# A change to a kernel

A Trainium2 kernel in Tile. Each change is traced through the code before it is run; then its result is given, and at the end why.

## The inputs

From the reference program:

~~~python
D_MODEL = 1024
BATCH = 1
SEQ = 2048
DEPTH = 1
DEC_BATCH = 8
DEC_SEQ = 16
PAST_LEN = 256
CHUNK = 64
N_PREV_CHUNKS = 8
ATT_PAST = N_PREV_CHUNKS * CHUNK
BAND = ATT_PAST + CHUNK
D_MIX = D_MODEL
D_ATT = D_MIX // 2
ATT_HEADS = 8
ATT_HEAD_DIM = D_ATT // ATT_HEADS
D_CONV = D_MIX - D_ATT
CONV_WIDTH = 31
REL_CLIP = 128
N_MEM = 256
MEM_HEADS = 4
MEM_HEAD_DIM = D_MODEL // MEM_HEADS
D_FF = -(-8 * D_MODEL // (3 * 256)) * 256
D_IN = 3 * D_ATT + 2 * D_CONV
EPS = 1e-6
NEG_INF = -1e30
kernel_name = "hybrid_streaming_encoder_step"
_drawn_inputs = setup_inputs
def setup_inputs(seed: int = 0) -> dict:
    key = jax.random.key(seed)
    ks = iter(jax.random.split(key, 40))
    f32 = jnp.float32
    nrm = lambda shape, s: jax.random.normal(next(ks), shape, f32) * s
    gain = lambda shape: 1.0 + nrm(shape, 0.02)
    R = min(ATT_PAST, PAST_LEN)
    return {
        "x_prompt": nrm((BATCH, SEQ, D_MODEL), 1.0),
        "x_sample": nrm((DEC_BATCH, DEC_SEQ, D_MODEL), 1.0),
        "cache_att_k": nrm((DEPTH, DEC_BATCH, R, ATT_HEADS, ATT_HEAD_DIM), 1.0),
        "cache_att_v": nrm((DEPTH, DEC_BATCH, R, ATT_HEADS, ATT_HEAD_DIM), 1.0),
        "cache_conv": nrm((DEPTH, DEC_BATCH, CONV_WIDTH - 1, D_CONV), 0.5),
        "cache_mem_k": nrm((DEPTH, DEC_BATCH, N_MEM, MEM_HEADS, MEM_HEAD_DIM), 1.0),
        "cache_mem_v": nrm((DEPTH, DEC_BATCH, N_MEM, MEM_HEADS, MEM_HEAD_DIM), 1.0),
        "mem_prompt": nrm((BATCH, N_MEM, D_MODEL), 1.0),
        "g_mix_pre": gain((DEPTH, D_MODEL)),
        "g_mix_post": gain((DEPTH, D_MODEL)),
        "w_in": nrm((DEPTH, D_MODEL, D_IN), D_MODEL ** -0.5),
        "rel_bias": nrm((DEPTH, ATT_HEADS, 2 * REL_CLIP + 1), 0.1),
        "conv_w": nrm((DEPTH, CONV_WIDTH, D_CONV), CONV_WIDTH ** -0.5),
        "conv_b": nrm((DEPTH, D_CONV), 0.01),
        "cln_g": gain((DEPTH, D_CONV)),
        "cln_b": nrm((DEPTH, D_CONV), 0.01),
        "w_out": nrm((DEPTH, D_MIX, D_MODEL), D_MIX ** -0.5),
        "g_mem_pre": gain((DEPTH, D_MODEL)),
        "g_mem_post": gain((DEPTH, D_MODEL)),
        "g_mem_kv": gain((DEPTH, D_MODEL)),
        "w_mq": nrm((DEPTH, D_MODEL, D_MODEL), D_MODEL ** -0.5),
        "w_mk": nrm((DEPTH, D_MODEL, D_MODEL), D_MODEL ** -0.5),
        "w_mv": nrm((DEPTH, D_MODEL, D_MODEL), D_MODEL ** -0.5),
        "w_mo": nrm((DEPTH, D_MODEL, D_MODEL), D_MODEL ** -0.5),
        "g_ffn_pre": gain((DEPTH, D_MODEL)),
        "g_ffn_post": gain((DEPTH, D_MODEL)),
        "w_gate": nrm((DEPTH, D_MODEL, D_FF), D_MODEL ** -0.5),
        "w_up": nrm((DEPTH, D_MODEL, D_FF), D_MODEL ** -0.5),
        "w_down": nrm((DEPTH, D_FF, D_MODEL), D_FF ** -0.5),
    }
def setup_inputs(seed=0):
    import zlib
    import numpy as np
    out = dict(_drawn_inputs(seed))
    spreads = {}
    factors = {'g_mix_pre': 2.788,
     'g_mix_post': 3.61,
     'rel_bias': 5.07,
     'conv_b': 3.786,
     'cln_g': 3.196,
     'cln_b': 6.872,
     'g_mem_pre': 4.542,
     'g_mem_post': 13.574,
     'g_mem_kv': 2.837,
     'g_ffn_pre': 11.198,
     'g_ffn_post': 22.425}
    for name, (base, spread) in spreads.items():
        noise = np.random.default_rng([zlib.crc32(name.encode()), seed]).standard_normal(out[name].shape)
        drawn = base * np.exp(spread * noise) if base else spread * noise
        out[name] = __import__('jax').numpy.asarray(drawn.astype(out[name].dtype))
    for name, factor in factors.items():
        out[name] = (out[name] * factor).astype(out[name].dtype)
    return out
~~~

## The kernel

This version passes the check below. Parts that the changes do not touch are left out, as marked.

~~~python
from contextlib import ExitStack
from itertools import islice
import concourse.bass as bass
import concourse.tile as tile
from concourse import mybir
from concourse.masks import make_identity
F32 = mybir.dt.float32
F32R = mybir.dt.float32r
BF16 = mybir.dt.bfloat16
AF = mybir.ActivationFunctionType
ALU = mybir.AluOpType
AX = mybir.AxisListType
PSUM = bass.MemoryType.PSUM
DRAM = bass.MemoryType.DRAM
P = 128
D = 1024
KC = D // P
NPT = 16
S_TILE = 16
H = 8
DH = 64
MH = 4
NM = 256
# ... lines 24 to 27 left out
DEC_S = 16
PAST = 256
EPS = 1e-6
NEG = -1e30
# ... lines 32 to 36 left out
SLAST = NPT * (H - 1) + 4
# ... lines 38 to 42 left out
GROUPS = [[[0, 1, 2], [3, 4, 5]], [[6, 7, 8], [9, 10, 11]], [[12, 13, 14], [15, S_TILE]]]
# ... lines 44 to 66 left out
class Region:
    def __init__(self):
        self.tags = {}
    def lay(self, arena, start, *entries):
        off = int(start * 256)
        for tag, kb, bufs in entries:
            step = -(-int(kb * 256) // 8) * 8
            self.tags[tag] = [[arena.find(off + i * step) for i in range(bufs)], step, 0]
            off += step * bufs
        return self
    def at(self, tag, kb, *places):
        self.tags[tag] = [[arena.find(int(o * 256)) for arena, offs in places for o in offs], int(kb * 256), 0]
        return self
    def tile(self, shape, dt, tag):
        entry = self.tags[tag]
        places, step, i = entry
        entry[2] = i + 1
        words = 1
        for d in shape[1:]:
            words *= d
        if dt == BF16:
            words //= 2
        assert words <= step, (tag, words, step)
        arena, off = places[i % len(places)]
        assert off + words <= arena.ap.shape[1], (tag, off, words)
        ap = arena.ap[:shape[0], off:off + words]
        if dt != arena.ap.dtype:
            ap = ap.bitcast(dt)
        if len(shape) > 2:
            names = "abcde"[:len(shape) - 1]
            ap = ap.rearrange("p (%s) -> p %s" % (" ".join(names), " ".join(names)),
                              **{c: d for c, d in zip(names[1:], shape[2:])})
        return ap
# ... lines 100 to 106 left out
class Build:
# ... lines 108 to 128 left out
    def early(self, ctx):
        phases = self.phases
        inner = ctx.enter_context(ExitStack())
        fa, fb = self.fa, self.fb = self.flex(ctx, (8192, F32)), self.flex(inner, (4096, F32))
        sbF, sbR, ps = self.sbF, self.sbR, self.ps
        self.w = Region().lay(sbF, 0, ("wf", 4, 3)).lay(sbR, 72, ("wh", 4, 4), ("wl", 4, 4))
# ... lines 135 to 151 stand in the diff
            self.phase_proj()
        if "att" not in phases:
            return
        self.kept = Region().lay(sbF, 0, ("attT", 32, 1), ("sums", 0.5, 1), ("attS", 2, 1))
        self.attT = self.t(self.kept, [P, 4, NPT * P], F32, "attT")
        self.sums = self.t(self.kept, [P, NPT, H], F32, "sums")
# ... lines 158 to 162 left out
    def nm(self, s):
        self.n += 1
        return f"{s}_{self.n}"
# ... lines 166 to 171 left out
    def t(self, pool, shape, dt, tag, bufs=None):
        if isinstance(pool, Region):
            return pool.tile(shape, dt, tag)
        kw = {} if bufs is None else {"bufs": bufs}
        return pool.tile(shape, dt, tag=tag, name=self.nm(tag), **kw)
# ... lines 177 to 180 left out
    def setup(self):
# ... lines 182 to 185 left out
        sb, ps = enter("sb"), enter("ps", space=PSUM)
        self.sbF = Arena(sb.tile([P, 13120], F32, tag="f", name="sbf"))
        sbr = Arena(sb.tile([P, 22528], F32R, tag="r", name="sbr"))
        self.xctx = ExitStack()
        sx = self.xctx.enter_context(self.tc.tile_pool(name=self.nm("sx"), bufs=1))
        self.sbR = Joined(sbr, Arena(sx.tile([P, 5120], F32R, tag="x", name="sbx")))
        self.ps = Arena(ps.tile([P, 4096], F32, tag="p", name="psb"))
# ... lines 193 to 198 left out
        self.qs = [self.dram(f"qs{i}", [2, P, NPT * P]) for i in range(4)]
        self.ks = [self.dram(f"ks{i}", [2, P, NPT * P]) for i in range(4)]
        self.vs = [self.dram(f"vs{i}", [P, 4, NPT, P]) for i in range(2)]
        self.cs = [self.dram(f"cs{i}", [P, 4 * P]) for i in range(NPT + 1)]
        self.x1 = [self.dram(f"x1_{i}", [P, D]) for i in range(NPT + 1)]
        self.x2 = [self.dram(f"x2_{i}", [P, D]) for i in range(NPT + 1)]
# ... lines 205 to 207 left out
    def bias_tables(self, pool):
        nc, A = self.nc, self.A
        fb = self.t(pool, [H, 768], F32, "fb")
        rv = self.t(pool, [H, 256], F32, "rv")
        nc.sync.dma_start(rv[:, :], A["rel_rev"])
        nc.vector.memset(fb[:, :511], 0.0)
        nc.vector.tensor_scalar(fb[:, :511], fb[:, :511], rv[:, 0:1], None, ALU.add)
        nc.vector.tensor_copy(fb[:, 511:767], rv[:, :])
        fd = self.t(self.dpool, [H, 768], F32, "fd")
        nc.sync.dma_start(fd[:, :767], fb[:, :767])
        yield
        toep = self.t(self.dpool, [H, P, 5 * P], F32, "toep")
        f0 = fd[0, :]
        nc.gpsimd.dma_start(toep[:, :, :], bass.AP(f0.tensor, f0.offset + 127, [[768, H], [-1, P], [1, 5 * P]]))
        self.toep = [toep[h] for h in range(H)]
    def rows(self, name, t):
        A = self.A
# ... lines 225 to 227 left out
    def wload(self, src, hi=None, lo=None):
# ... lines 229 to 239 left out
        nc.tensor.matmul(ps, lh, rh, start=start, stop=False, **kw)
        nc.tensor.matmul(ps, lh, rl, start=False, stop=False, **kw)
        nc.tensor.matmul(ps, ll, rh, start=False, stop=stop, **kw)
    def mm3h(self, y, lh, ll, rh, rl, start, stop):
        nc = self.nc
        for x, (l, r) in enumerate(((lh, rh), (lh, rl), (ll, rh))):
# ... lines 246 to 268 left out
        ps = self.t(pspool, [P, KC, P], F32, tag)
# ... lines 270 to 273 left out
    def prenorm_halves(self, pool, pspool, xt, gbc, hi, lo):
# ... lines 275 to 277 left out
        for k0 in range(0, KC, 4):
# ... lines 279 to 281 left out
            sl = slice(k0, k0 + 4)
            nc.scalar.copy(hi[:, sl, :], ps[:, :, :])
            nc.vector.tensor_tensor(lo[:, sl, :], ps[:, :, :], hi[:, sl, :].bitcast(F32), ALU.subtract)
    def postnorm(self, pool, y, xt, gbc, dst, dma=None, bufs=2):
# ... lines 286 to 290 left out
        nc.gpsimd.dma_start(dst, o[:, :])
    def finish(self, pool, y, xt, gbc, dst, parts, engine):
        nc = self.nc
        cols = [slice(x * D // parts, (x + 1) * D // parts) for x in range(parts)]
# ... lines 295 to 297 left out
        for x, c in enumerate(cols):
            nc.scalar.activation(junk[:, c], y[:, c], AF.Square, accum_out=ss[:, x:x + 1])
            engine.tensor_tensor(yg[:, c], y[:, c], gbc[:, c], ALU.mult)
# ... lines 301 to 303 left out
        for c in cols:
            nc.vector.scalar_tensor_tensor(xt[:, c], yg[:, c], r[:, :], xt[:, c], ALU.mult, ALU.add)
            nc.sync.dma_start(dst[:, c], xt[:, c])
# ... lines 307 to 310 left out
    def phase_mem(self):
        nc, A = self.nc, self.A
        fa, fb = self.fa, self.fb
        pool = (Region().lay(self.sbF, 26, ("xt", 4, 2), ("gbc", 4, 1), ("yf", 1, 3), ("fb", 3, 1), ("rv", 1, 1))
                .lay(self.sbF, 24, ("junk", 2, 1)).lay(fb, 0, ("f1o", 8, 2))
                .lay(fa, 0, ("f2o", 8, 2), ("ot", 4, 2), ("ss", 0.03125, 6), ("rstd", 0.03125, 6))
                .lay(self.sbR, 24, ("mh", 8, 1), ("ml", 8, 1), ("yh", 8, 2), ("yl", 8, 2)))
# ... lines 318 to 331 left out
        for which, wn, on in ((0, "w_mk", "new_mem_k_prompt"), (1, "w_mv", "new_mem_v_prompt")):
# ... lines 333 to 335 left out
            ot = [self.t(pool, [P, D], F32, "ot", 2) for _ in range(2)]
# ... lines 337 to 343 left out
            for j in range(KC):
                wh, wl = self.wload(A[wn][j])
                ps = self.t(ps_mm, [P, 512], F32, "mm")
                for k in range(KC):
                    c = slice(k * P, (k + 1) * P)
# ... lines 349 to 360 left out
            if which == 0:
                for h in range(MH):
                    ws = [self.wload(A["w_mqT"][2 * h + c]) for c in range(2)]
                    fo = self.t(pool, [P, KC, NM], F32, "f1o", 2)
                    for ic in range(KC):
                        ps = self.t(ps_mm, [P, 512], F32, "mm")
                        cc = slice(ic * P, (ic + 1) * P)
# ... lines 368 to 373 left out
            else:
                for h in range(MH):
                    ws = [self.wload(A["w_mo"][2 * h + c]) for c in range(2)]
                    fo = self.t(pool, [P, 2, D], F32, "f2o", 2)
                    for kb in range(2):
                        for o in range(2):
                            ps = self.t(ps_mm, [P, 512], F32, "mm")
                            oc = slice(o * 512, (o + 1) * 512)
                            kk = slice(kb * P, (kb + 1) * P)
# ... lines 383 to 387 left out
        for _ in tables:
            pass
    def phase_proj(self):
        nc, A = self.nc, self.A
# ... lines 392 to 398 stand in the diff
        cvec = self.t(pool, [P, 3, 4], F32, "cvec", 1)
        nc.sync.dma_start(cvec[:, 0, :], A["conv_b"])
        nc.sync.dma_start(cvec[:, 1, :], A["cln_g"])
        nc.sync.dma_start(cvec[:, 2, :], A["cln_b"])
        nc.vector.tensor_scalar(cwt[:, :, :], cwt[:, :, :], 0.5, None, ALU.mult)
        half = self.t(pool, [P, 2, 4], F32, "half", 1)
        nc.vector.tensor_scalar(half[:, :, :], cvec[:, 1:3, :], 0.5, None, ALU.mult)
        us = self.t(pool, [P, 4, DEC_B, HALO + DEC_S], F32, "us")
        def conv_halo():
            for i in range(2):
                cc = self.t(pool, [P, D], F32, "xt", 2)
                nc.sync.dma_start(cc[:120, :512], A["cache_conv"][i * 120:(i + 1) * 120, :])
                pt = self.t(ps_tr, [P, 4, P], F32, "tr")
                for j in range(4):
                    nc.tensor.transpose(pt[:, j, :120], cc[:120, j * P:(j + 1) * P], self.ident[:120, :120])
                for j in range(4):
# ... lines 415 to 422 stand in the diff
                nc.sync.dma_start(xt[:, :], self.rows("x", t))
                self.prenorm_halves(pool, ps_tr, xt, gbc, hh[:, :, i * P:(i + 1) * P], hl[:, :, i * P:(i + 1) * P])
            return hh, hl, len(sub) * P, sum(1 for t in sub if t != S_TILE) * P
        def project(blk, hsub):
            hh, hl, n, _ = hsub
            wh, wl = blk
            ps = self.t(ps_mm, [P, 512], F32, "mm")
            for k in range(KC):
                c = slice(k * P, (k + 1) * P)
                self.mm3(ps[:, :n], wh[:, c], wl[:, c], hh[:, k, :n], hl[:, k, :n], k == 0, k == KC - 1)
            return ps
        self.nsub = 0
# ... lines 435 to 446 left out
        def tick():
            for x, q in enumerate((vq, pq)):
# ... lines 449 to 459 left out
        def conv_pool(o, src, j, shape):
            nc.scalar.activation(o, src(0), AF.Identity, scale=cwt[:, j, 0:1], bias=cvec[:, 0, j:j + 1])
            for w in range(1, CW):
                yield
                tmp = self.t(pool, [P, 6 * P], F32, "ctmp", 2)
# ... lines 465 to 467 left out
        def conv_norm(t, cts, off):
# ... lines 469 to 484 left out
            for j in range(4):
                nc.scalar.activation(z[:, j, :], pz[:, j, :], AF.Identity, scale=half[:, 0, j:j + 1],
                                     bias=half[:, 1, j:j + 1])
# ... lines 488 to 499 left out
        def pairs(tiles, cts, first=0):
            norms = [conv_norm(t, cts, (first + x) * P) for x, t in enumerate(tiles)]
# ... lines 502 to 506 left out
        for gi, subs in enumerate(GROUPS):
            last = gi == len(GROUPS) - 1
            tiles = [t for s in subs for t in s]
            npr = sum(1 for t in tiles if t != S_TILE)
# ... lines 511 to 516 stand in the diff
                ut = self.t(pool, [P, HALO + 6 * P], F32, "ut", 6)
                if gi == 0:
                    nc.gpsimd.memset(ut[:, :HALO], 0.0)
                else:
                    nc.gpsimd.tensor_copy(ut[:, :HALO], prev_u[0][j][:, prev_u[1]:prev_u[1] + HALO])
# ... lines 522 to 525 left out
                for hsub in hs:
                    _, _, n, npc = hsub
# ... lines 528 to 533 left out
                    nc.vector.scalar_tensor_tensor(ut[:, HALO + off:HALO + off + npc], sg[:, :npc], 1.0, pv[:, :npc],
                                                   ALU.add, ALU.mult)
                    if npc < n:
                        nc.vector.scalar_tensor_tensor(us[:, j, :, HALO:],
                                                       sg[:, npc:n].rearrange("p (s w) -> p s w", w=DEC_S), 1.0,
                                                       pv[:, npc:n].rearrange("p (s w) -> p s w", w=DEC_S),
                                                       ALU.add, ALU.mult)
                    off += npc
# ... lines 542 to 544 left out
                if j < 3 or last:
# ... lines 546 to 550 left out
                if npr < len(tiles):
# ... lines 552 to 555 left out
            x_ = "x" if last else ""
            if last:
                vq += pairs(tiles[:-1], cts)
            for cg in range(2):
                wv = [self.wload(A["w_v"][cg, kh]) for kh in range(2)]
                for hsub, sub in zip(hs, subs):
                    hh, hl, _, _ = hsub
                    for i, t in enumerate(sub):
                        ps = self.t(ps_mm, [P, 512], F32, "mm")
                        tc_ = slice(i * P, (i + 1) * P)
                        for k in range(KC):
                            wh, wl = wv[k // 4]
                            c = slice((k % 4) * 256, (k % 4 + 1) * 256)
                            self.mm3(ps[:, :256], hh[:, k, tc_], hl[:, k, tc_], wh[:, c], wl[:, c], k == 0, k == KC - 1)
                        tick()
                        if t >= 12:
                            vo = self.t(pool, [P, 256], F32, "vo")
                            nc.scalar.copy(vo[:, :], ps[:, :256])
                            if t == S_TILE:
                                nc.sync.dma_start(self.vsamp[:, cg * 256:(cg + 1) * 256], vo[:, :])
                                nc.sync.dma_start(
                                    A["new_att_v_sample"][:, PAST - DEC_S:, cg * 256:(cg + 1) * 256], vo[:, :])
                            else:
                                nc.sync.dma_start(
                                    A["new_att_v_prompt"][(t - 12) * P:(t - 11) * P, cg * 256:(cg + 1) * 256], vo[:, :])
                        if t != S_TILE:
                            vv = self.t(pool, [P, 4, P], F32R, "vv", 2)
                            src = ps[:, :256].rearrange("p (h d) -> p h d", d=DH)
                            nc.scalar.copy(vv[:, :, :DH], src)
                            nc.vector.tensor_tensor(vv[:, :, DH:], src, vv[:, :, :DH].bitcast(F32), ALU.subtract)
                            nc.sync.dma_start(self.vs[cg][:, :, t, :], vv[:, :, :].bitcast(F32))
            if not last:
                nxt = [norm_sub(GROUPS[gi + 1][0])]
            if last:
# ... lines 590 to 596 left out
                for j in range(4):
                    uc = self.t(pool, [P, P], F32, "kx" + x_, 2)
# ... lines 599 to 602 left out
                nc.sync.dma_start(A["new_conv_sample"][:, HALO - DEC_S:, :],
                                  un[:, :, :].rearrange("p a b -> p (a b)"))
            def qk(which, j, blk, x):
                hsub, sub = hs[x], subs[x]
                dst = self.qs[j] if which == 0 else self.ks[j]
# ... lines 608 to 615 stand in the diff
                    nc.vector.scalar_tensor_tensor(sl[:, :npc], ps[:, :npc], 0.125,
                                                   sh[:, :npc].bitcast(F32), ALU.mult, ALU.subtract)
                    if npc < n:
                        nc.scalar.activation(self.qsamp[:, j, :], ps[:, npc:n], AF.Copy, scale=0.125)
                else:
                    nc.scalar.copy(sh[:, :npc], ps[:, :npc])
                    nc.vector.tensor_tensor(sl[:, :npc], ps[:, :npc], sh[:, :npc].bitcast(F32), ALU.subtract)
                    if npc < n:
                        nc.scalar.copy(self.ksamp[:, j, :], ps[:, npc:n])
                    for i, t in enumerate(sub):
                        if t < 12:
                            continue
                        kx = self.t(pool, [P, P], F32, "kx" + x_, 2)
                        nc.scalar.copy(kx[:, :], ps[:, i * P:(i + 1) * P])
                        pt = self.t(ps_tr, [P, 4, P], F32, "tr")
                        nc.tensor.transpose(pt[:, 0, :], kx[:, :], self.ident[:, :])
                        if j == 0:
                            kos[t] = self.t(pool, [P, 512], F32, "ko")
                        nc.scalar.copy(kos[t][:, j * P:(j + 1) * P], pt[:, 0, :])
                        if j < 3:
                            continue
                        if t == S_TILE:
# ... lines 638 to 650 stand in the diff
                    qk(w, 3, blks[w], x)
                if x == 0 and not last:
                    nxt.append(norm_sub(GROUPS[gi + 1][1]))
            if not last:
                vq += pq
                pq.clear()
                vq += pairs(tiles, cts)
            while pq:
                pump(pq, 1)
            if last:
                vq += pairs(tiles[-1:], cts, len(tiles) - 1)
        while vq:
# ... lines 663 to 682 stand in the diff
            nc.vector.tensor_tensor_reduce(out=z[:, :w], in0=ps, in1=bias, scale=-1.0, scalar=3e38,
                                           op0=ALU.add, op1=ALU.min, accum_out=nmx[:, :])
            nc.scalar.activation(z[:, :w], z[:, :w], AF.Exp, bias=nmx[:, :], scale=-1.0, accum_out=sm)
            return z
        def sample(s):
            kc = self.t(pool, [P, 2, 512], F32, "kc", 2)
            nc.sync.dma_start(kc[:, :, :], A["cache_att_k"][s].rearrange("(b p) d -> p b d", p=P))
            vc = self.t(pool, [P, 2, 512], F32, "vc", 2)
            nc.sync.dma_start(vc[:, :, :], A["cache_att_v"][s].rearrange("(b p) d -> p b d", p=P))
            vn = self.t(pool, [DEC_S, 512], F32, "vn", 2)
            nc.sync.dma_start(vn[:, :], self.vsamp[s * DEC_S:(s + 1) * DEC_S, :])
            yield
            kt = self.t(pool, [P, 4, PAST + DEC_S], F32, "kt", 1)
            for c2 in range(0, 4, 2):
                pt = self.t(ps_t, [P, 2, 2, P], F32, "t")
                for c in range(2):
                    for b in range(2):
                        cc = slice((c2 + c) * P, (c2 + c + 1) * P)
                        nc.tensor.transpose(pt[:, c, b, :], kc[:, b, cc], self.ident[:, :])
                nc.scalar.copy(kt[:, c2:c2 + 2, :PAST].rearrange("p c (b k) -> p c b k", k=P), pt[:, :, :, :])
                yield
            nc.gpsimd.tensor_copy(kt[:, :, PAST:], self.ksamp[:, :, s * DEC_S:(s + 1) * DEC_S])
            yield
            qb = qbds[s % 2]
            for o in range(2):
                rr = slice(o * DH, (o + 1) * DH)
                nc.vector.tensor_copy(qb[rr, :, o * DEC_S:(o + 1) * DEC_S],
                                      self.qsamp[rr, :, s * DEC_S:(s + 1) * DEC_S])
# ... lines 711 to 713 left out
            for c in range(4):
                nc.tensor.matmul(ps, qb[:, c * P:(c + 1) * P], kt[:, c, :], start=c == 0, stop=c == 3)
            sm = self.t(pool, [P, 1], F32, "sm", 2)
            z = softmax_band(ps, n, bs[:, :], sm[:, :])
            nc.vector.reciprocal(sm[:, :], sm[:, :])
            nc.gpsimd.tensor_scalar(z[:, :n], z[:, :n], sm[:, :], None, ALU.mult)
# ... lines 720 to 724 left out
            pp = self.t(pool, [P, 3, P], F32, "pp", 1)
            nc.scalar.copy(pp[:, :2, :], pt[:, :2, :])
            nc.scalar.copy(pp[:DEC_S, 2, :], pt[:DEC_S, 2, :])
            yield
            po = self.t(ps_o, [P, 4, 32], F32, "o")
            for c in range(4):
                cc, hc = slice(c * P, (c + 1) * P), slice(c * 32, (c + 1) * 32)
                for b in range(2):
                    nc.tensor.matmul(po[:, c, :], vc[:, b, cc], pp[:, b, hc], start=b == 0, stop=False)
                nc.tensor.matmul(po[:, c, :], vn[:, cc], pp[:DEC_S, 2, hc], start=False, stop=True)
# ... lines 735 to 756 stand in the diff
            nb = t - j0 + 1
            n = nb * P
            tq = slice(t * P, (t + 1) * P)
            ps = self.t(ps_s, [P, 8, P], F32, "s")
            a = 1 if nb == 5 else 0
            for lo, hi in ([(1, 4), (4, 6)] if nb == 5 else [(0, nb)]):
                kk = slice((j0 + lo - a) * P, (j0 + hi - a) * P)
                for x, kx in enumerate((k2, kl)):
                    nc.tensor.matmul(ps[:, lo:hi, :], q2[:, tq], kx[:, kk], start=x == 0, stop=x == 1)
            return softmax_band(ps[:, a:a + nb, :].rearrange("p a b -> p (a b)"), n, bt[:, W5 - n:], sm)
        def transp(zs, t, quad):
            if t % 4 == 0:
                quad = [self.t(pool, [P, 20, P], F32R, f"p{c}{t // 4 % 2}") for c in "hl"]
# ... lines 770 to 784 left out
        def values(h, hd, t, quad):
            v2 = hd[3]
# ... lines 787 to 789 left out
            for x, (src, j) in enumerate(ops):
                a, b = max(0, j - t), min(4, j + 5 - t)
                off = a * W5 + (j - t - a + 4) * P
                nc.tensor.matmul(po[:, a:b, :], v2[:, j, :],
                                 bass.AP(src.tensor, src.offset + off, [src.ap[0], [W5 - P, b - a], [1, P]]),
                                 start=x == 0, stop=x == len(ops) - 1, skip_group_check=True)
            tmp = self.t(pool, [DH, 4 * P], F32, "otmp", 2)
            nc.scalar.copy(tmp[:, :], po[DH:].rearrange("p a b -> p (a b)"))
            rr = slice((h % 2) * DH, (h % 2 + 1) * DH)
# ... lines 799 to 805 stand in the diff
        qbds = []
        for _ in range(2):
            qb = self.t(pool, [P, 4, P + 2 * DEC_S], F32, "qbd")
            nc.gpsimd.memset(qb[:, :, :], 0.0)
            qbds.append(qb)
# ... lines 811 to 814 left out
        LT = 4
        LV = 6
        for i in range(n + LV + 1):
            if i < n:
                h, t = units[i]
# ... lines 820 to 826 stand in the diff
                h, t = units[u]
                quads[u // 4] = transp({x: zq.get((h, x)) for x in range(t - t % 4, t + 1)}, t, quads.get(u // 4))
            u = i - LV
            if 0 <= u < n and u % 4 == 3:
                h, t = units[u]
                values(h, heads[h], t - 3, quads.pop(u // 4))
            if i % NPT and (i % 2 == 0 or i > SLAST):
                next(fill, None)
            if i == n - NPT:
                self.selectors()
            if i in WEIGH:
                for _ in self.weigh(WEIGH.index(i), ps_t, "t"):
                    pass
            if i in (n - 13, n - 11, n - 9, n - 7):
                next(self.wo_load)
# ... lines 842 to 848 stand in the diff
        nc.vector.tensor_copy(expand[:, :, :, :].rearrange("p a b d -> p (a b) d"),
                              eye[:, :].unsqueeze(2).to_broadcast([2 * H, H, DH]))
        self.expand = expand[:, :, :, :].rearrange("p a b d -> p a (b d)")
        self.rts = {}
    def weigh(self, t, ps, tag):
# ... lines 854 to 856 left out
        rs = self.t(pool, [P, 2, H], F32R, "rs", 2)
        nc.vector.tensor_copy(rs[:, 0, :], rc[:, :])
        nc.vector.tensor_tensor(rs[:, 1, :], rc[:, :], rs[:, 0, :].bitcast(F32), ALU.subtract)
        yield
        pt = self.t(ps, [P, 512], F32, tag)
        nc.tensor.transpose(pt[:2 * H, :P], rs[:, :, :].bitcast(F32).rearrange("p a h -> p (a h)"),
                            self.ident[:, :])
        self.rts[t] = self.t(pool, [2 * H, P], F32R, "rt")
        nc.scalar.copy(self.rts[t][:, :], pt[:2 * H, :P])
    def out_weights(self):
# ... lines 867 to 873 stand in the diff
            self.w, self.lo_engine = pool, nc.gpsimd if engine == "P" else nc.vector
            self.wo.append(self.wload(self.A["w_out"][k], hi, lo))
            if k == 3:
                pool.at("wf", 4, (self.sbF, [34.5, 38.5, 42.5]))
            yield
    def mixout(self, ctx):
        nc, A = self.nc, self.A
        sbF, sbR = self.sbF, self.sbR
        fr, ff = self.flex(ctx, (4096, F32R)), self.fa
        pool = (Region().lay(sbF, 34.5, ("wf", 4, 3), ("gbc", 4, 1))
                .at("ct", 2, (ff, [2, 10])).lay(ff, 0, ("an", 2, 1)).lay(ff, 5, ("po", 4, 1))
                .lay(ff, 12, ("junk", 2, 1), ("xt", 4, 2), ("sh", 4, 1), ("ss", 0.03125, 6), ("rstd", 0.03125, 6),
                     ("nmx", 0.03125, 1), ("sm", 0.03125, 1), ("ri", 0.03125, 1)).lay(ff, 28, ("sgain", 4, 1))
# ... lines 887 to 893 stand in the diff
        ws, self.w = self.wo, pool
        gbc = self.gain(pool, "g_mix_post", "gbc")
        def prep(t):
            ct = self.t(pool, [P, 4, P], F32, "ct", 2)
            nc.sync.dma_start(ct[:, :, :].rearrange("p a b -> p (a b)"), self.cs[t])
            if t == S_TILE:
                att = self.attS[:, :, :]
            else:
                rt = self.rts.pop(t)
                pt = self.t(ps_p, [P, 512], F32, "p")
                for j in range(4):
                    nc.tensor.matmul(pt[:, j * P:(j + 1) * P], self.expand[:, j, :], rt[:, :], start=True, stop=True)
# ... lines 906 to 911 left out
            for sl, src in ((slice(4, 8), ct[:, :, :]), (slice(0, 4), att)):
                nc.scalar.copy(mh[:, sl, :], src)
                nc.vector.tensor_tensor(ml[:, sl, :], src, mh[:, sl, :].bitcast(F32), ALU.subtract)
# ... lines 915 to 921 left out
        order = [S_TILE] + list(range(NPT))
# ... lines 923 to 927 left out
        for i, t in enumerate(order):
# ... lines 929 to 932 left out
            y = [self.t(ps_y, [P, 512], F32, "y")[:, :] for _ in range(2)]
# ... lines 934 to 941 left out
            for _ in pre:
# ... lines 943 to 946 left out
            cols = [slice(o * 512, (o + 1) * 512) for o in range(2)]
# ... lines 948 to 957 left out
        for _ in fill:
            pass
    def cross_sample(self, pool, ps_so, ps_p):
# ... lines 961 to 965 left out
        h = self.t(pool, [P, D], F32, "sh", 1)
# ... lines 967 to 971 left out
        def split(src):
            hi = self.t(pool, [P, D], F32R, "kvh")
            lo = self.t(pool, [P, D], F32R, "kvl")
# ... lines 975 to 981 left out
        def transposed(src, dst, scale=1.0):
            th = self.t(pool, [P, KC, P], F32R, "sTh", 1)
            tl = self.t(pool, [P, KC, P], F32R, "sTl", 1)
            for half in range(2):
                sl = slice(4 * half, 4 * half + 4)
                pt = self.t(ps_p, [P, 4, P], F32, "p")
                for k in range(4):
                    nc.tensor.transpose(pt[:, k, :], src(4 * half + k), self.ident[:, :])
                nc.scalar.activation(th[:, sl, :], pt[:, :, :], AF.Copy, scale=scale)
                nc.vector.scalar_tensor_tensor(tl[:, sl, :], pt[:, :, :], scale, th[:, sl, :].bitcast(F32),
                                               ALU.mult, ALU.subtract)
                yield
            dst += [th, tl]
# ... lines 995 to 1001 left out
        def places(s):
            own = s * DEC_S
            other = (own + 64) % P
            return [slice(o, o + DEC_S) for o in (own, other)]
# ... lines 1006 to 1008 left out
        def pad(s, T):
            if s >= 2:
                blank(s - 2)
            for c, src in zip(places(s), T):
# ... lines 1013 to 1017 left out
        def gather(dst, src, g):
            own, other = slice(g * 64, g * 64 + 64), slice(64 - g * 64, P - g * 64)
            nc.scalar.copy(dst[own], src[other])
            nc.vector.tensor_tensor(dst[own], dst[own], src[own], ALU.add)
        col = lambda x: lambda k: x[:, k * P:(k + 1) * P]
# ... lines 1023 to 1035 left out
        def keys(s, half):
# ... lines 1037 to 1039 left out
            kl = self.t(pool, [P, 4, NM], F32R, "kvl")
            for b in range(2):
                bs = slice(b * P, (b + 1) * P)
# ... lines 1043 to 1052 left out
        for x, (s, half) in enumerate(jobs):
            kh, kl = next(ahead)
# ... lines 1055 to 1069 left out
        nmx = self.t(pool, [P, MH], F32, "nmx", 1)
        nc.vector.tensor_reduce(nmx[:, :], z[:, :, :], axis=AX.X, op=ALU.max, negate=True)
        sm = self.t(pool, [P, MH], F32, "sm", 1)
# ... lines 1073 to 1111 left out
    def phase_cross(self, ctx):
        nc, A = self.nc, self.A
        sbF, sbR = self.sbF, self.sbR
        fr = Joined(*self.flex(ctx, *[(1024, F32R)] * 11))
# ... lines 1116 to 1129 left out
        def load(src, tag, engine=nc.vector):
# ... lines 1131 to 1137 left out
        def norm(t):
            xt = self.t(pool, [P, D], F32, "xt", 4)
            nc.sync.dma_start(xt[:, :], self.x1[t])
            hh = self.t(pool, [P, KC, P], F32R, "sh", 3)
            hl = self.t(pool, [P, KC, P], F32R, "sl", 3)
            self.prenorm(pool, ps_t, xt, gpre, hh[:, :, :], hl[:, :, :], tag="t", keep=True)
            return xt, hh, hl
        def scores(hh, hl, where="s"):
# ... lines 1146 to 1149 left out
            nmx = self.t(pool, [P, MH], F32, "nmx", 2)
            nc.vector.tensor_reduce(nmx[:, :], sv, axis=AX.X, op=ALU.max, negate=True)
            z = self.t(pool, [P, MH, NM], F32, "z", 2)
            sm = self.t(pool, [P, MH], F32, "sm", 2)
# ... lines 1154 to 1178 left out
        def natural(g, p):
# ... lines 1180 to 1183 left out
            dst = self.hn[g]
# ... lines 1185 to 1215 left out
        for t in range(NPT):
            pp = probs(z) if t < NPT - 1 else self.last_probs
# ... lines 1218 to 1231 left out
    def shift_caches(self, name, s):
        keep = PAST - DEC_S
        src = self.A["cache_att_" + name][s, DEC_S:, :]
        dst = self.A[f"new_att_{name}_sample"][s, :keep, :]
        order = [[512, keep], [PAST * 512, 2], [1, 512]]
        self.nc.sync.dma_start(bass.AP(dst.tensor, dst.offset, order), bass.AP(src.tensor, src.offset, order))
    def gate_up(self, ctx):
        nc, A = self.nc, self.A
        sbF, sbR = self.sbF, self.sbR
# ... lines 1241 to 1296 left out
        for g in range(3):
            n = sum(p[2] for p in PAIRS[g])
            for fp in range(NF // 2):
# ... lines 1300 to 1303 left out
                for x in range(2):
# ... lines 1305 to 1334 left out
                    dst = af[:, 0 if x == 0 else 2, :n]
# ... lines 1336 to 1343 left out
                    dst = af[:, 3 if x == 0 else 5, :n]
# ... lines 1345 to 1371 left out
    def down(self, ctx):
        nc, A = self.nc, self.A
        sbF, sbR = self.sbF, self.sbR
# ... lines 1375 to 1517 left out
def kernel(**inputs):
# ... lines 1519 to 1522 left out
    for name, a in layout(inputs).items():
        arrays[f"in_{name}_dram"] = a
        A[name] = nc.dram_tensor(f"in_{name}_dram", a.shape, mybir.dt.from_np(a.dtype), kind="ExternalInput").ap()
    for i, (name, shape, _) in enumerate(_OUTS):
        A[name] = nc.dram_tensor(f"out_{i}_dram", shape, F32, kind="ExternalOutput").ap()
# ... lines 1528 to 1531 left out
~~~

## The check

Each version is built for the chip and then run in the instruction-level simulator with its race detector on. The run must end, and the outputs must be finite and agree with the reference within bounds. A version can fail by a data race, a semaphore race, a deadlock, NaN or inf, wrong values, a read of memory that it has not written, or a refusal by the build. The simulator fills memory that was never written with NaN and refuses most reads of bytes that still belong to an earlier tile. Tile gives a tile its slot at its first write; tiles of one tag take their slots in the order in which the code first writes them, while other ready work may be reordered; a deadlock over slots is found when the kernel is built. The race detector takes semaphore waits and drains, with what follows from them, as order. Queue order serves between TensorE's matmuls and transposes, except in the row-tile case below; on another engine it does not order a compute instruction's write after an earlier compute instruction's read, whatever the distance. It also counts as data races, when nothing orders them, two engines on one PSUM bank and 32-partition quadrant, reads included; two matmuls from different row tiles of one tiling mode into one bank and quadrant; and two Pool instructions in which different Q7 cores both read or both write the same 16 partitions, the cores being counted from each operand's start partition. A wait on an engine's compute instruction covers its earlier compute instructions. Most reads of SBUF or PSUM bytes last written under another tensor's name are refused, padding included.

## Change 1, to the kernel above

~~~diff
--- before.py
+++ after.py
@@ -135,17 +135,19 @@
         self.psa = Region().lay(ps, 0, ("mm", 2, 4), ("tr", 4, 2))
         self.ap = (Region()
                    .lay(sbF, 12, ("gbc", 4, 1), ("xt", 4, 2), ("junk", 2, 1), ("ut", 3.1171875, 6))
-                   .lay(sbF, 12, ("qhx", 1.5, 2), ("qlx", 1.5, 2), ("kxx", 0.5, 2), ("vo", 1, 3), ("ko", 2, 5))
+                   .lay(sbF, 12, ("qkx", 3, 2), ("kxx", 0.5, 2), ("vo", 1, 3), ("ko", 2, 5))
                 .lay(sbF, 44.75, ("us", 5.75, 1), ("cwt", 0.484375, 1), ("cvec", 0.0625, 1), ("half", 0.0625, 1))
                    .lay(fb, 0, ("ct", 3, 5), ("bst", 0.03125, 2), ("bmv", 0.03125, 2), ("ss", 0.03125, 6),
                         ("rstd", 0.03125, 6))
                    .lay(fa, 0, ("xn", 2, 2), ("z", 2, 2), ("th", 2, 1), ("sg", 1.5, 2),
-                        ("ctmp", 3, 2), ("qh", 1.5, 2), ("ql", 1.5, 2), ("kx", 0.5, 2))
+                        ("ctmp", 3, 2), ("qk", 3, 2), ("kx", 0.5, 2))
                    .lay(sbR, 0, *[(f"h{c}{i}", 12, 1) for i in range(3) for c in "hl"])
+                   .lay(sbR, 56, ("hhz", 8, 1), ("hlz", 8, 1))
                    .lay(sbR, 104, ("vv", 2, 2)))
         smp = Region().lay(fa, 28, ("qsamp", 2, 1), ("ksamp", 2, 1))
         self.qsamp = self.t(smp, [P, 4, P], F32, "qsamp")
         self.ksamp = self.t(smp, [P, 4, P], F32, "ksamp")
+        self.att_pools()
         if "mem" in phases:
             self.phase_mem()
         if "proj" in phases:
@@ -392,7 +394,6 @@
         pool = self.ap
         ps_mm = ps_tr = Region().lay(self.ps, 0, ("mm", 2, 4), ("tr", 2, 2), ("ca", 4, 1))
         self.lo_engine = nc.gpsimd
-        big = [P, KC, 3 * P]
         gbc = self.gain(pool, "g_mix_pre", "gbc")
         cwt = self.t(pool, [P, 4, CW], F32, "cwt", 1)
         nc.sync.dma_start(cwt[:, :, :], A["conv_w"])
@@ -415,8 +416,8 @@
                     nc.scalar.activation(us[:, j, 4 * i:4 * i + 4, :HALO],
                                          pt[:, j, :120].rearrange("p (s w) -> p s w", w=HALO), AF.Copy, scale=2.0)
         def norm_sub(sub):
-            hh = self.t(pool, big, F32R, f"hh{self.nsub % 3}", 1)
-            hl = self.t(pool, big, F32R, f"hl{self.nsub % 3}", 1)
+            x = self.nsub % 3 if len(sub) == 3 else "z"
+            hh, hl = [self.t(pool, [P, KC, len(sub) * P], F32R, f"h{c}{x}", 1) for c in "hl"]
             self.nsub += 1
             for i, t in enumerate(sub):
                 xt = self.t(pool, [P, D], F32, "xt", 2)
@@ -511,6 +512,9 @@
             L = npr * P
             t0 = tiles[0]
             hs = nxt
+            if last:
+                first = self.head_tiles(0)
+                self.head_load(0, first, 0, t0)
             uts = []
             cts = []
             for j in range(4):
@@ -608,8 +612,8 @@
                 _, _, n, npc = hsub
                 ps = project(blk, hsub)
                 tick()
-                sh = self.t(pool, [P, 3 * P], F32R, "qh" + x_, 2)
-                sl = self.t(pool, [P, 3 * P], F32R, "ql" + x_, 2)
+                sp = self.t(pool, [P, 2, 3 * P], F32R, "qk" + x_, 2)
+                sh, sl = sp[:, 0, :], sp[:, 1, :]
                 col = t0 * P + (hs[0][3] if x else 0)
                 if which == 0:
                     nc.scalar.activation(sh[:, :npc], ps[:, :npc], AF.Copy, scale=0.125)
@@ -638,13 +642,16 @@
                             nc.sync.dma_start(A["new_att_k_sample"][:, PAST - DEC_S:, :], kos[t][:, :])
                         else:
                             nc.sync.dma_start(A["new_att_k_prompt"][(t - 12) * P:(t - 11) * P, :], kos[t][:, :])
-                nc.sync.dma_start(dst[0, :, col:col + npc], sh[:, :npc].bitcast(F32))
-                nc.sync.dma_start(dst[1, :, col:col + npc], sl[:, :npc].bitcast(F32))
+                nc.sync.dma_start(dst[:, :, col:col + npc].rearrange("c p n -> p c n"),
+                                  sp[:, :, :npc].bitcast(F32))
             for j in range(3):
                 for which in (1, 0):
                     blk = self.wload(A["w_in"][which * 4 + j])
                     for x in range(2):
                         qk(which, j, blk, x)
+                if last and j == 0:
+                    self.head_load(0, first, t0, NPT)
+                    self.head0 = first
             blks = {w: self.wload(A["w_in"][w * 4 + 3]) for w in (1, 0)}
             for x in range(2):
                 for w in (1, 0):
@@ -663,20 +670,41 @@
             pump(vq, 1)
         nc.sync.dma_start(A["new_conv_sample"][:, :HALO - DEC_S, :],
                           A["cache_conv"].rearrange("(s w) d -> s w d", w=HALO)[:, DEC_S:, :])
+    def att_pools(self):
+        sbF, sbR, fa, fb = self.sbF, self.sbR, self.fa, self.fb
+        self.attp = (Region().lay(sbF, 34.5, ("kc", 4, 2), ("kt", 4.25, 1), ("pp", 1.5, 1), ("vn", 2, 1))
+                     .at("z", 2.5, (fa, [24]), (fb, [0, 2.5, 5]), (fa, [10, 12.5, 15, 17.5]))
+                     .lay(fb, 7.5, ("vc", 4, 2), ("nmx", 0.03125, 12), ("sm", 0.03125, 2))
+                     .lay(fa, 0, ("qbd", 2.5, 2), ("otmp", 2, 1), ("bs", 1.0625, 1)).lay(fa, 19, ("bt", 2.5, 2))
+                     .lay(sbR, 0, ("q20", 8, 1), ("k20", 8, 1), ("kl0", 8, 1), ("q21", 8, 1), ("k21", 8, 1), ("kl1", 8, 1),
+                          ("v20", 8, 1), ("ph1", 10, 1), ("pl1", 10, 1), ("ph0", 10, 1))
+                     .lay(sbR, 88, ("pl0", 10, 1), ("v21", 8, 1)))
+    def head_tiles(self, h):
+        nc, pool, odd = self.nc, self.attp, h % 2
+        row = [P, NPT * P]
+        q2, k2, kl = [self.t(pool, row, F32R, f"{n}{odd}", 1) for n in ("q2", "k2", "kl")]
+        v2 = self.t(pool, [P, NPT, P], F32R, f"v2{odd}", 1)
+        bt = self.t(pool, [P, 5 * P], F32, "bt", 2)
+        nc.sync.dma_start(bt[:, :], self.toep[h][:, :])
+        nc.gpsimd.memset(bt[:DH, 5 * P - DH:], NEG)
+        nc.gpsimd.memset(bt[DH:, :DH], NEG)
+        return q2, k2, kl, v2, bt
+    def head_load(self, h, tiles, a, b):
+        nc = self.nc
+        q2, k2, kl, v2, _ = tiles
+        c = slice(a * P, b * P)
+        rr = slice(h % 2 * DH, (h % 2 + 1) * DH)
+        for o in range(2):
+            half = slice(o * DH, (o + 1) * DH)
+            for dst, src in ((k2, self.ks[h // 2][0]), (q2, self.qs[h // 2][o]), (kl, self.ks[h // 2][1])):
+                nc.sync.dma_start(dst[half, c].bitcast(F32), src[rr, c])
+        nc.sync.dma_start(v2[:, a:b, :].bitcast(F32), self.vs[h // 4][:, h % 4, a:b, :])
     def attention(self):
         nc, A = self.nc, self.A
-        sbF, sbR, ps, fa, fb = self.sbF, self.sbR, self.ps, self.fa, self.fb
-        pool = (Region().lay(sbF, 34.5, ("kc", 4, 2), ("kt", 4.25, 1), ("pp", 1.5, 1), ("vn", 2, 1))
-                .at("z", 2.5, (fa, [15, 17.5, 20, 22.5, 25]), (fb, [0, 2.5, 5]))
-                .lay(fb, 7.5, ("vc", 4, 2), ("nmx", 0.03125, 12), ("sm", 0.03125, 2))
-                .lay(fa, 0, ("qbd", 2.5, 2), ("otmp", 2, 1), ("bs", 1.0625, 1)).lay(fa, 10, ("bt", 2.5, 2))
-                .at("q20", 8, (sbR, [0])).at("k20", 8, (sbR, [8])).at("kl0", 8, (sbR, [16])).at("v20", 8, (sbR, [72]))
-                .at("q21", 8, (sbR, [24])).at("k21", 8, (sbR, [32])).at("kl1", 8, (sbR, [40])).at("v21", 8, (sbR, [80]))
-                .lay(sbR, 48, ("ph0", 10, 1), ("pl0", 10, 1)).lay(sbR, 88, ("ph1", 10, 1), ("pl1", 10, 1)))
+        ps, pool = self.ps, self.attp
         ps_s = ps_t = ps_o = Region().lay(ps, 0, ("s", 4, 2), ("t", 2, 3), ("o", 2, 1))
         W5 = 5 * P
         toep = self.toep
-        row = [P, NPT * P]
         def softmax_band(ps, w, bias, sm):
             z = self.t(pool, [P, W5], F32, "z", 6)
             nmx = self.t(pool, [P, 1], F32, "nmx", 12)
@@ -735,22 +763,6 @@
             ss = slice(s * DEC_S, (s + 1) * DEC_S)
             nc.vector.tensor_copy(self.attS[:DH, :, ss], po[:DH, :, :DEC_S])
             nc.vector.tensor_copy(self.attS[DH:, :, ss], po[DH:, :, DEC_S:])
-        def load_head(h):
-            jj, odd = h // 2, h % 2
-            rr = slice(odd * DH, (odd + 1) * DH)
-            q2 = self.t(pool, row, F32R, f"q2{odd}", 1)
-            k2 = self.t(pool, row, F32R, f"k2{odd}", 1)
-            kl = self.t(pool, row, F32R, f"kl{odd}", 1)
-            v2 = self.t(pool, [P, NPT, P], F32R, f"v2{odd}", 1)
-            nc.gpsimd.dma_start(q2[:, :], self.qs[jj][:, rr, :])
-            for c, dst in ((0, k2), (1, kl)):
-                nc.gpsimd.dma_start(dst[:, :], self.ks[jj][c, rr, :].unsqueeze(0).to_broadcast([2, DH, NPT * P]))
-            nc.gpsimd.dma_start(v2[:, :, :], self.vs[h // 4][:, h % 4, :, :])
-            bt = self.t(pool, [P, W5], F32, "bt", 2)
-            nc.sync.dma_start(bt[:, :], toep[h][:, :])
-            nc.gpsimd.memset(bt[:DH, W5 - DH:], NEG)
-            nc.gpsimd.memset(bt[DH:, :DH], NEG)
-            return q2, k2, kl, v2, bt
         def scores(hd, t, sm):
             q2, k2, kl, v2, bt = hd
             j0 = max(0, t - 4)
@@ -799,7 +811,7 @@
             nc.vector.tensor_tensor(self.attT[rr, h // 2, t * P:(t + 4) * P], po[:DH].rearrange("p a b -> p (a b)"),
                                     tmp[:, :], ALU.add)
         units = [(h, t) for h in range(H) for t in range(NPT)]
-        heads = {0: load_head(0)}
+        heads = {0: self.head0}
         bs = self.t(pool, [P, PAST + DEC_S], F32, "bs")
         for h in range(H):
             nc.sync.dma_start(bs[h * DEC_S:(h + 1) * DEC_S, :], toep[h][:DEC_S, PAST:2 * PAST + DEC_S])
@@ -820,7 +832,8 @@
                 if t == 0:
                     fill = sample(h)
                 if t == 6 and h + 1 < H:
-                    heads[h + 1] = load_head(h + 1)
+                    heads[h + 1] = self.head_tiles(h + 1)
+                    self.head_load(h + 1, heads[h + 1], 0, NPT)
                 zq[h, t] = scores(heads[h], t, self.sums[:, t, h:h + 1])
             u = i - LT
             if 0 <= u < n:
@@ -842,7 +855,7 @@
     def selectors(self):
         nc = self.nc
         pool = self.wp = Region().lay(self.fa, 27.5, ("eye", 0.03125, 1), ("rc", 0.03125, 2)).lay(
-            self.sbR, 68, ("expand", 2, 1), ("rt", 0.5, 3), ("rs", 0.0625, 2))
+            self.sbR, 86, ("expand", 2, 1)).lay(self.sbR, 106, ("rt", 0.5, 3), ("rs", 0.0625, 2))
         eye = self.t(pool, [2 * H, H], F32, "eye")
         nc.vector.tensor_tensor(eye[:, :], self.ident[:2 * H, :H], self.ident[:2 * H, H:2 * H], ALU.add)
         expand = self.t(pool, [2 * H, 4, 2, DH], F32R, "expand")
@@ -867,7 +880,7 @@
         nc = self.nc
         pool = Region().at("wf", 4, (self.sbF, [34.5]), (self.fb, [7.5]))
         self.wo = []
-        for k, (o, engine) in enumerate(zip((0, 8, 16, 72, 24, 32, 48, 56), "PPPPVPVP")):
+        for k, (o, engine) in enumerate(zip((0, 8, 16, 48, 24, 32, 72, 56), "PPPPVPVP")):
             pool.lay(self.sbR, o, (f"woh{k}", 4, 1), (f"wol{k}", 4, 1))
             hi = self.t(pool, [P, D], F32R, f"woh{k}")
             lo = self.t(pool, [P, D], F32R, f"wol{k}")
@@ -887,7 +900,7 @@
                 .lay(fr, 0, ("pad0", 4, 1), ("pad1", 4, 1))
                 .at("mh", 4, (sbR, [40, 88])).at("ml", 4, (sbR, [44, 92]))
                 .lay(sbR, 96, ("sTh", 4, 1), ("sTl", 4, 1))
-                .at("kvh", 4, (sbR, [64, 80]), (fr, [8])).at("kvl", 4, (sbR, [104, 84]), (fr, [12])))
+                .at("kvh", 4, (sbR, [64, 80]), (fr, [8])).at("kvl", 4, (sbR, [68, 84]), (fr, [12])))
         ps_y = ps_p = ps_so = Region().lay(self.ps, 0, ("y", 2, 3), ("p", 2, 3), ("so", 4, 1))
         for _ in self.wo_load:
             pass
~~~

### Trace

1. The hunks, in order, with offsets in KiB per partition.
- `early`: `qh`/`ql` become `qk` (fa 19-25), `qhx`/`qlx` become `qkx` (sbF 12-18). `hhz`/`hlz` are laid at sbR 56-72. `att_pools()` is called early.
- `phase_proj`, `norm_sub`: a two-tile sub uses tag `z`.
- Last group: `head_tiles(0)`, then `head_load` of tiles 0-12, and of 12-16 after `j == 0`.
- `qk`: one tile `sp`, one DMA for both parts.
- `att_pools`: new places for `z`, `bt`, heads, `ph`/`pl`.
- `attention`: uses `self.head0`; later heads load at `t == 6` over nc.sync.
- `selectors`: `expand` at sbR 86, `rt`/`rs` at 106.
- `out_weights`: k=3 moves to 48, k=6 to 72.
- `mixout`: the first `kvl` place moves from 104 to 68.

2. `qk` tiles. `[P, 2, 3 * P]` is 768 words, exactly 3 KiB. Neighbours stay put: `kx` begins at 25 and `kxx` at 18, as before. The DMA takes `c p n -> p c n` on the DRAM side and `sp[:, :, :npc]` on SBUF; both are 128 x 2 x npc, partition in dim 0. This is legal and fills `dst[0]` and `dst[1]`.

3. The `hh`/`hl` buffers. hh0 0-12, hl0 12-24, hh1 24-36, hl1 36-48, hh2 48-60, hl2 60-72. Subs 0, 1, 2, 3 use 0, 1, 2, 0; sub 4 uses 1; sub 5 `[15, S_TILE]` uses z. Does z overwrite hh2 while it is read? Group 1 has hs = (2, 0), and z is written after `x == 0` has issued both `qk(w, 3, ...)`, the last readers of sub 2. It closes there, since all these are slices of one arena tile whose overlaps are tracked.

4. Head 0 loaded early. At the last group, q20 0-8, k20 8-16, kl0 16-24 lie over sub 3's buffers, whose readers were all issued in group 1. v20 48-56 lies under hhz at 56. The last group reads hh1/hl1 (24-48) and z (56-72), so nothing live is hit. Data: `t0` = 12; tiles 0-11 of ks[0], qs[0], vs[0] come from groups 0 and 1. Tiles 12-15 are loaded after the V loop and after `j == 0`. The halves match the removed `load_head`: q2 half o takes `qs[0][o][rr]`, k2 and kl repeat one part in both halves. bt slot 0 is at fa 19-21.5: `ctmp` ends at 19, and `qk` at 19-25 is unused in the last group, which takes `qkx`. It closes.

5. The attention places in fa. qbd 0-5, otmp 5-7, bs 7-8.0625. z has eight places in turn: fa 24; fb 0, 2.5, 5; fa 10, 12.5, 15, 17.5. bt is at 19-21.5 and 21.5-24. Does z's eighth place meet bt? `z` is `[P, W5]`, 640 words, so place 7 spans words 4480-5119 of fa. bt slot 0 begins at word 4864. Words 4864-5119 belong to z columns 384-639 and to bt columns 0-255. The overlap is 1 KiB, and `Region.tile` checks only the step and the arena end, so the build does not object.

6. First consequence. In head 0 the eighth z call is index 7, at t=7 unless a sample's z comes first. A sample's z needs several `next(fill)` at even i from i=2: loads, two `c2` steps, the copy, then z, so it is at i=10 or later. At t=7, nb=5 and n=640, so `z[:, :w]` covers columns 384-639 and replaces bt slot 0's columns 0-255. From t=8 on, head 0 reads `bt[:, 0:]` with exponentials for the bias and without the mask `bt[DH:, :DH]` = NEG. These scores are finite and wrong. All accesses are in one tile and tracked, so this is no race.

7. Second consequence, the opposite direction: does a bt load land on a live z? Head h+1 is loaded at t=6 of head h, before that unit's `scores`. Slot 0 is loaded when h is odd. Sample z calls: each head's comes after its t=6 and before its end, so h of them precede. Calls before the load are 16h + 6 + h.
- h=1: 23 calls, indices 0-22; place 7 last held index 15, already consumed.
- h=3: 57 calls, indices 0-56. Index 51 is (3,0), so index 55, place 7, is (3,4). `LT = 4` with i=54 means units through t=1 have been transposed, and t=2 follows in this trip; (3,4) is still unread.

8. What then reaches (3,4). `head_tiles(4)` takes bt call index 4, slot 0. It issues `dma_start(bt...)`, then `memset(bt[DH:, :DH], NEG)`. The memset writes -1e30 over partitions 64-127, z columns 384-447. (3,4) has n=640, so those columns are part of its band. Tracked order puts the memset after z's Exp write and before the transposes at i=56, so it holds on every schedule.

9. Where -1e30 goes. `transp` makes the `ph`/`pl` quads, whose inner lines are left out; it receives `zq[(3,4)]`. `values` multiplies by v2 and adds into `attT`: 64 keys times -1e30 gives about 1e30 to 1e31, still finite in fp32. `weigh`'s reciprocal comes from `sums`, taken before the damage and not large, so it does not remove such a size. `w_out` mixes it into y of about 1e30. The normalisation then squares y: the printed helper has `AF.Square, accum_out=ss`. A square near 1e60 exceeds the fp32 maximum near 3.4e38, so ss becomes inf. The exact norm lines in `mixout` are left out, but `g_mix_post` is applied there. A reciprocal root of inf may be 0, which could leave the output finite though wrong.

10. Heads 1 to 7 in sbR. Head odd 24-48, ph1 56-66, pl1 66-76, ph0 76-86, pl0 88-98, v21 98-106: disjoint. No item crosses the join at 88. `expand` 86-88, `rt` 106-107.5 and `rs` after it are free in attention. During head 7 the first four weights take 0-24 and 48-56, all of head 6's buffers. This closes.

11. `mixout`. `kvl` has places 68 and 84; the second spans 84-88 and `expand` is now 86-88. `expand` is read by `prep(t)` for tiles while `cross_sample` splits keys into `kvl`. Their interleaving is left out; if a `kvl` write precedes a later `prep`, the weighing is wrong. This is a possible second fault.

12. Weighing. No race, since every overlap is inside one tracked arena tile; no lack of space; no unwritten read. The bias overwritten in step 6 is certain and gives finite errors. The mask written over z(3,4) in step 8 is also certain, and its square overflows before outputs are compared. Non-finite data on the way is expected first; finite wrong values are the alternative if the overflow passes unnoticed.

Verdict before the run: it produces NaN or inf (chance of passing: 3 in 100).

### Result

The version produced NaN or inf.

~~~text
NonfiniteError: dt.float32@psb_72_set+512:[[4096, 128], [1, 512]]_acted has 32768 nonfinite elements, 50%
~~~

## Trying a fix

Steps 5, 7, 8 and 9: query rows 64-127 of tile 4, squared, are 64 x 512 = 32768 elements, 50%. Tile 4 is sixth in `order`, so its first `y` is call 10, place 1, `+512`. Step 11's `kvl`/`expand` overlap is mended too.

~~~diff
--- before.py
+++ after.py
@@ -674,5 +674,5 @@
         sbF, sbR, fa, fb = self.sbF, self.sbR, self.fa, self.fb
         self.attp = (Region().lay(sbF, 34.5, ("kc", 4, 2), ("kt", 4.25, 1), ("pp", 1.5, 1), ("vn", 2, 1))
-                     .at("z", 2.5, (fa, [24]), (fb, [0, 2.5, 5]), (fa, [10, 12.5, 15, 17.5]))
+                     .at("z", 2.5, (fa, [24]), (fb, [0, 2.5, 5]), (fa, [9, 11.5, 14, 16.5]))
                      .lay(fb, 7.5, ("vc", 4, 2), ("nmx", 0.03125, 12), ("sm", 0.03125, 2))
                      .lay(fa, 0, ("qbd", 2.5, 2), ("otmp", 2, 1), ("bs", 1.0625, 1)).lay(fa, 19, ("bt", 2.5, 2))
@@ -856,12 +856,15 @@
         nc = self.nc
         pool = self.wp = Region().lay(self.fa, 27.5, ("eye", 0.03125, 1), ("rc", 0.03125, 2)).lay(
-            self.sbR, 86, ("expand", 2, 1)).lay(self.sbR, 106, ("rt", 0.5, 3), ("rs", 0.0625, 2))
+            self.sbR, 104, ("expand", 2, 1)).lay(self.sbR, 106, ("rt", 0.5, 3), ("rs", 0.0625, 2))
         eye = self.t(pool, [2 * H, H], F32, "eye")
         nc.vector.tensor_tensor(eye[:, :], self.ident[:2 * H, :H], self.ident[:2 * H, H:2 * H], ALU.add)
-        expand = self.t(pool, [2 * H, 4, 2, DH], F32R, "expand")
+        self.eye = eye
+        self.rts = {}
+    def expander(self):
+        nc, eye = self.nc, self.eye
+        expand = self.t(self.wp, [2 * H, 4, 2, DH], F32R, "expand")
         nc.vector.tensor_copy(expand[:, :, :, :].rearrange("p a b d -> p (a b) d"),
                               eye[:, :].unsqueeze(2).to_broadcast([2 * H, H, DH]))
         self.expand = expand[:, :, :, :].rearrange("p a b d -> p a (b d)")
-        self.rts = {}
     def weigh(self, t, ps, tag):
         nc, pool = self.nc, self.wp
@@ -905,4 +908,5 @@
         for _ in self.wo_load:
             pass
+        self.expander()
         ws, self.w = self.wo, pool
         gbc = self.gain(pool, "g_mix_post", "gbc")
~~~

The last four `z` places now fill fa 9-19, after `bs` at 8.0625 and before `bt` at 19. `expand` is written in `mixout`, once head 7 has finished with `v21`, at sbR 104-106, between `sTl` and `rt`; `eye` at fa 27.5 is still whole there. The remaining risk is a left-out line that uses `expand` earlier, or a second fault that the infinities hid. Both look modest. Chance of passing: 82 in 100.

The patched version passed the check.

The run confirms that the patched version passes the check; it was not run on a chip. Moving `z` down to 9-19 cures the overlap with `bt`. The `expand` move was not tested alone. It gives up building `expand` inside attention: `expander` now writes it at the start of `mixout`. The `+512` reading assumes that no left-out line takes a `y` earlier.

## Why change 1 failed

The deciding rule comes from the code: `Region.tile` hands out places by count and checks only the step and the arena's end, never one tag against another. Before the change `bt` lay at fa 10-15 and `z` began at 15, so the two only met at an edge. A chip would be harmed: the bytes are overwritten in tracked order, whatever the checker does (not run).

The trace in hindsight. The forecast was right. Steps 5 and 8 decided it, and both hold. Step 9 rested on left-out norm lines and allowed a finite output; the result settles that doubt.

Step 11's second overlap, `kvl` at 84-88 over `expand` at 86-88, is real, but whether it does harm rests on left-out interleaving. The failing run stopped before settling it. The patched version removes it together with the first fault, so its pass does not show whether it mattered.

To carry over. When hand-placed buffers are moved inside one arena, add start plus size for every place of every tag against its neighbour. For an overlap, count calls in both directions, since a load or memset may hit a tile still waiting to be read.
